# A change to a kernel

A Trainium2 kernel in Tile. Each change is traced through the code before it is run; then its result is given, and at the end why.

## The inputs

From the reference program:

~~~python
D_MODEL = 1024
BATCH = 1
SEQ = 256
DEPTH = 2
CHUNK = 64
Q_BLOCK = 128
N_A_LAYERS = (DEPTH + 1) // 2
N_B_LAYERS = DEPTH - N_A_LAYERS
A_HEADS = 16
A_HEAD_DIM = D_MODEL // A_HEADS
B_HEADS = 16
NOPE_DIM = 64
ROPE_DIM = 32
V_DIM = 64
Q_RANK = 768
KV_RANK = 256
ROPE_THETA = 10000.0
N_EXPERTS = 16
N_GROUPS = 4
EXPERTS_PER_GROUP = N_EXPERTS // N_GROUPS
GROUP_SCORE_TOP = 2
TOP_K = 2
D_EXPERT = 512
EPS = 1e-6
DEPTH_2 = 4
N_MIXERS = 3
N_RET = (DEPTH_2 + 2) // 3
N_MOBA = (DEPTH_2 + 1) // 3
N_DIFF = DEPTH_2 // 3
RET_HEADS = 4
RET_DK = D_MODEL // RET_HEADS
RET_DV = 2 * RET_DK
RET_CHUNK = 128
ROPE_BASE = 10000.0
ATTN_HEADS = 16
HEAD_DIM = D_MODEL // ATTN_HEADS
MOBA_BLOCK = 256
MOBA_TOPK = 3
MOBA_Q_CHUNK = 16
DIFF_HEADS = ATTN_HEADS // 2
DIFF_V_DIM = 2 * HEAD_DIM
ATTN_Q_BLOCK = 128
REL_BUCKETS = 32
REL_MAX_EXACT = REL_BUCKETS // 2
REL_MAX_DISTANCE = 1024
D_FF = 4 * D_MODEL
NEG = -1e30
_drawn_inputs = setup_inputs
def setup_inputs(seed=0):
    out = dict(first_inputs(seed))
    for name, value in second_inputs(seed + 1).items():
        if name != "x":
            out[name + "_2"] = value
    return out
def setup_inputs(seed=0):
    import zlib
    import numpy as np
    out = dict(_drawn_inputs(seed))
    spreads = {}
    factors = {'b_norm_g': 8.0,
     'b_q_norm_g': 8.0,
     'moba_q_norm_2': 8.0,
     'moba_k_norm_2': 8.0,
     'diff_q_norm_2': 8.0,
     'diff_k_norm_2': 8.0,
     'diff_subln_2': 22.395}
    for name, (base, spread) in spreads.items():
        noise = np.random.default_rng([zlib.crc32(name.encode()), seed]).standard_normal(out[name].shape)
        drawn = base * np.exp(spread * noise) if base else spread * noise
        out[name] = __import__('jax').numpy.asarray(drawn.astype(out[name].dtype))
    for name, factor in factors.items():
        out[name] = (out[name] * factor).astype(out[name].dtype)
    return out
~~~

## The kernel

This version passes the check below. Parts that the changes do not touch are left out, as marked.

~~~python
import math
from contextlib import ExitStack, contextmanager, nullcontext
import numpy as np
import concourse.bass as bass
import concourse.tile as tile
from concourse import mybir
from concourse._compat import with_exitstack
F32 = mybir.dt.float32
F32R = mybir.dt.float32r
BF = mybir.dt.bfloat16
I32 = mybir.dt.int32
AF = mybir.ActivationFunctionType
OP = mybir.AluOpType
AX = mybir.AxisListType
PSUM = bass.MemoryType.PSUM
D = 1024
S = 256
NT = S // 128
# ... lines 19 to 21 left out
RAW = 5
BOTH = (True, True)
HM = 3
# ... lines 25 to 40 stand in the diff
    ident = np.eye(128, dtype=f)
    inv = f(10000.0) ** (-np.arange(0, 256, 2, dtype=f) / f(256))
    ang = (np.arange(S, dtype=f)[:, None] * inv[None, :].astype(f)).astype(f)
# ... lines 44 to 72 left out
    return {"ident": ident, "ret": ret, "first": first, "narrow": narrow,
            "sel": sel.reshape(16, 2048)}
class Net:
    def __init__(self, ctx, tc, I, C, out):
        self.ctx, self.tc, self.nc, self.I, self.out = ctx, tc, tc.nc, I, out
        nc = self.nc
# ... lines 79 to 85 stand in the diff
        self.raw = e(tc.tile_pool(name="raw", bufs=RAW))
        self.hl = e(tc.tile_pool(name="hl", bufs=HL))
        self.part = UNIT // 2
        self.hp = e(tc.tile_pool(name="hp", bufs=1))
        self.cm = e(tc.tile_pool(name="cm", bufs=2))
        self.sm = e(tc.tile_pool(name="sm", bufs=3))
        self.c = self.one.tile([128, 8], F32, name="c")
        nc.sync.dma_start(self.c, I["c"].rearrange("b (k p) -> p (b k)", p=128))
        self.ident = self.one.tile([128, 128], F32, name="ident")
        nc.sync.dma_start(self.ident, C["ident"])
        self.C = C
        self.x = self.one.tile([128, NT, D], F32, name="x")
        self.r = self.one.tile([128, NT], F32, name="rx")
        self.diag = self.one.tile([128, NT, 128], F32, name="diag")
        self.jk = e(tc.tile_pool(name="jk", bufs=1))
        self.pending = None
    def bank(self, tag):
        return self.ps.tile([128, 512], F32, name="%s__%s_" % (tag, self.ph), tag=tag, bufs=self.banks[tag])
    def pacc(self):
        return self.bank("acc")
    def ppj(self):
        return self.bank("pj")
    def pat(self):
        return self.bank("at")
    def psc(self):
        return self.bank("sc")
    def load(self, ap, k, n):
        raw = self.raw.tile([128, UNIT], F32, name="raw", tag="raw")
# ... lines 114 to 120 stand in the diff
        r = self.load(ap, k, n).rearrange("p k n -> p (k n)")
        wh, wl = [], []
        step = max(1, self.part // n)
        for k0 in range(0, k, step):
            m = min(step, k - k0)
# ... lines 126 to 137 stand in the diff
        return wh, wl
    def rows(self, w, k0, kn, c0, cn):
        return w[k0 * 128:(k0 + kn) * 128, c0:c0 + cn].rearrange("(k p) n -> p k n", p=128)
    def tok_mm(self, ps, hT, tok, unit, kn, k0, first, last):
# ... lines 142 to 144 left out
        t = slice(tok * 128, tok * 128 + 128)
        for k in range(kn):
            mm(ps, hi[:, k0 + k, t], wh[k], start=first and k == 0, stop=False)
            mm(ps, hi[:, k0 + k, t], wl[k], start=False, stop=False)
            mm(ps, lo[:, k0 + k, t], wh[k], start=False, stop=last and k == kn - 1)
    def feat_mm(self, ps, hT, unit, kn, c0, cn=128):
# ... lines 151 to 153 left out
        c = slice(c0, c0 + cn)
# ... lines 155 to 158 left out
    def acc_mm(self, acc, aT, units, first, last):
# ... lines 160 to 162 left out
        for tok in range(NT):
# ... lines 164 to 174 left out
    def to_T(self, src, dst, k0, tok, n=4, gain=None, diag=None):
        nc = self.nc
        hi, lo = dst
        ps = self.pat()
# ... lines 179 to 185 left out
            t = self.cm.tile([128, 512], F32, name="xg", tag="xg")[:, :n * 128].rearrange("p (k t) -> p k t", k=n)
# ... lines 187 to 200 left out
    def phase(self, name, **banks):
        self.ph = name.replace("_", "")
        self.banks = banks or dict(acc=4, pj=2, at=2)
        with self.tc.tile_pool(name=name, bufs=2, reuse_waits="tile") as p, \
                self.tc.tile_pool(name=name + "_ps", bufs=1, space=PSUM, reuse_waits="tile") as ps:
# ... lines 206 to 210 left out
        self.nc.scalar.dma_start(g, bass.AP(tensor=ap_row.tensor, offset=ap_row.offset, ap=[[0, 128], [1, n]]))
        return g
    def rsqrt(self, v, n):
# ... lines 214 to 221 left out
        cols = [slice(i, i + 1) for i in range(n)] if n <= 2 else []
# ... lines 223 to 230 left out
    def rstd(self, srcs, n):
        nc = self.nc
        c = len(srcs)
        m = max(len(s) for s in srcs)
        ss = self.sm.tile([128, c, m], F32, name="ss", tag="ss%d_%d" % (c, m))
        for i, pieces in enumerate(srcs):
# ... lines 237 to 243 stand in the diff
        else:
            nc.vector.tensor_scalar(v, ss[:, :, 0], EPS, None, op0=OP.add)
        return self.rsqrt(v, c)
    def prenorm(self, gain):
        x = self.x
        hT = self.new_hT()
        diag = self.pending
        if diag is not None:
            g = self.sm.tile([128, 8], F32, name="gfg", tag="gfg")
            self.nc.vector.tensor_tensor(g, gain, self.column("final_norm_g", 0), OP.mult)
            gain = g
        for tok in range(NT):
            for half in range(2):
                self.to_T(x[:, tok, half * 512:half * 512 + 512], hT, half * 4, tok, gain=gain[:, half * 4:half * 4 + 4],
                          diag=None if diag is None else diag[:, tok, :])
        if diag is not None:
            self.final_norm()
        r = self.rstd([[x[:, tok, 0:512], x[:, tok, 512:1024]] for tok in range(NT)], D)
        return hT, r
    def add_x(self, acc, scale=None):
        nc, x = self.nc, self.x
        for tok in range(NT):
            for half in range(2):
                xs = x[:, tok, half * 512:half * 512 + 512]
                if scale is None:
                    i = nc.vector.tensor_tensor(xs, acc[tok][half], xs, OP.add)
# ... lines 270 to 276 stand in the diff
        done = 0
        for g in range(n):
            aTs[g] = mix(g, *cur)
            if g + 1 < n:
                cur = proj(g + 1)
            last = g - lag if g + 1 < n else n - 2
            while done <= last:
# ... lines 284 to 286 left out
    def heads(self, proj, mix, wo, gate=None):
# ... lines 288 to 290 left out
        def add(xs, ps, g):
            if gate is not None:
# ... lines 293 to 299 stand in the diff
            if g < 3:
                cur = proj(g + 1)
            self.spare()
        if gate is not None:
            gate = self.gate(gate)
        for j in range(4):
            u = self.unit(self.rows(wo, 0, 6, j * 256, 256), 6, 256)
# ... lines 307 to 309 left out
            c = slice(j * 256, j * 256 + 256)
            add(x[:, :, c], ps.rearrange("p (t n) -> p t n", t=NT),
                None if gate is None else gate[:, None, c].to_broadcast([128, NT, 256]))
            self.spare()
        if gate is not None:
            warm = self.sm.tile([128, 1], F32, name="warm", tag="warm")
            nc.scalar.activation(warm, aT[0][:, 7, S - 1:S].bitcast(F32), AF.Sigmoid)
        wh, wl = self.unit(self.rows(wo, 6, 2, 0, 1024), 2, 1024)
        for tok in range(NT):
            for half in range(2):
                c = slice(half * 512, half * 512 + 512)
# ... lines 321 to 329 left out
    def _mlp(self, i):
# ... lines 331 to 335 left out
        acc = self.new_acc()
        def up(c):
            aT = self.new_aT()
            for j in range(2):
# ... lines 340 to 347 left out
                nc.scalar.copy(h, rl)
                nc.vector.tensor_tensor(aT[1][:, 2 * j:2 * j + 2, :].rearrange("p k t -> p (k t)"), rl,
                                        h.bitcast(F32), OP.subtract)
            return aT
        def down(c, aT):
            us = [self.unit(self.rows(wd, c * 4 + 2 * j, 2, 0, 1024), 2, 1024) for j in range(2)]
            self.acc_mm(acc, aT, us, c == 0, c == 7)
        def up_tok():
            aT = self.new_aT()
            us = [self.unit(self.rows(wu, 0, 8, j * 256, 256), 8, 256) for j in range(2)]
# ... lines 358 to 365 left out
            return aT
        prev = up_tok()
# ... lines 368 to 373 stand in the diff
        with self.phase("ret%d" % i):
            self._retention(i, j)
    def _retention(self, i, j):
# ... lines 377 to 381 left out
        hT, r = self.prenorm(self.column("norm1_2", i * D))
        w, wo = self.I["ret_w_in_2"][j], self.I["ret_w_out_2"][j]
        acc = self.new_acc()
        def rotary(c0):
            u = self.unit(self.rows(w, 0, 8, c0, 256), 8, 256)
# ... lines 387 to 393 left out
            nc.vector.tensor_tensor(a, pv, cos[:, None, :].to_broadcast([128, 2, S]), OP.mult)
            nc.vector.tensor_tensor(b, pv, sin[:, None, :].to_broadcast([128, 2, S]), OP.mult)
# ... lines 396 to 398 left out
        def proj(h):
            v = self.wk.tile([128, NT, 512], F32, name="rv", tag="rv")
            g = self.wk.tile([128, NT, 512], F32, name="rg", tag="rg")
            for kind, c0 in (("v", 2048 + h * 512), ("g", 4096 + h * 512)):
                us = [self.unit(self.rows(w, 4 * m, 4, c0, 512), 4, 512) for m in range(2)]
                pss = [self.ppj() for _ in range(NT)]
                for tok in range(NT):
# ... lines 406 to 409 left out
                    else:
                        nc.scalar.activation(g[:, tok], pss[tok], AF.Silu, scale=r[:, tok:tok + 1])
# ... lines 412 to 414 left out
        def mix(h, q, k, v, g):
            ps = self.pat()
# ... lines 417 to 426 left out
            for tok in range(NT):
                po = self.pat()
                nc.tensor.matmul(po, sd[:, tok * 128:tok * 128 + 128], v[:, 0], start=True, stop=tok == 0)
                if tok:
                    nc.tensor.matmul(po, sd[:, 256:384], v[:, 1], start=False, stop=True)
# ... lines 432 to 441 stand in the diff
                og = self.wk.tile([128, 512], F32, name="og", tag="og")
                nc.vector.scalar_tensor_tensor(og, po, rr, g[:, tok], op0=OP.mult, op1=OP.mult)
                self.to_T(og, aT, 0, tok)
            return aT
        def out(h, aT):
            us = [self.unit(self.rows(wo, h * 4 + 2 * m, 2, 0, 1024), 2, 1024) for m in range(2)]
            self.acc_mm(acc, aT, us, h == 0, h == 3)
        self.pipeline(proj, mix, out)
        self.add_x(acc)
    def probs(self, q, k, bias, qb, scale=1.0):
# ... lines 452 to 482 left out
    def attend(self, q, k, v, bias, qb, scale=1.0):
# ... lines 484 to 492 left out
        po = self.pat()
        for (h, kb, _), t in zip(blocks, pT):
            nc.tensor.matmul(po[:, h * 64:h * 64 + 64], t, v(kb, h), start=kb == 0, stop=kb == nb - 1)
        nc.vector.tensor_tensor(o.rearrange("p (h d) -> p h d", d=64),
                                po[:, :256].rearrange("p (h d) -> p h d", d=64),
                                rs.rearrange("p m s -> p (m s)")[:, :, None].to_broadcast([128, 4, 64]), OP.mult)
        return o
    def make_bias(self):
        nc = self.nc
        n = self.mods.tile([32, 768], F32, name="narrow", tag="gate", bufs=1)
        nc.scalar.dma_start(n, self.C["narrow"][:, 0:768])
        self.dist = nc.dram_tensor("bias_by_distance", (16, 384), F32, kind="Internal").ap()
        self.bias = nc.dram_tensor("bias_rows", (16, 128, 385), F32, kind="Internal").ap()
        rb = self.wk.tile([32, 16], F32, name="rb", tag="rb")
        nc.scalar.dma_start(rb, self.I["rel_bias_2"])
        ps = self.pat()
        nc.tensor.matmul(ps[:16, :384], rb, n[:, 0:384], start=True, stop=True)
# ... lines 510 to 521 stand in the diff
                                            ap=[[384, 128], [128 * 385, 4], [1, 256]]))
        return t
    def head_gain(self, ap, factor):
# ... lines 525 to 534 left out
    def _attn_layer(self, i, kind):
# ... lines 536 to 555 left out
        def proj(g):
# ... lines 557 to 559 left out
            bias = self.load_bias(g)
            ss = self.sm.tile([128, NT, 8], F32, name="qss", tag="qss")
            pss = []
            for tok in range(NT):
# ... lines 564 to 566 left out
                sq = self.wk.tile([128, 512], F32, name="sq", tag="sq")
# ... lines 568 to 593 left out
        def mix(g, aT, qT, kT, v, bias):
# ... lines 595 to 600 left out
            for qb in range(NT):
                nb = qb + 1
                if diff:
# ... lines 604 to 611 left out
                    po = self.pat()
# ... lines 613 to 616 left out
                    ss = self.sm.tile([128, 2], F32, name="dss", tag="dss")
                    for dh in range(2):
                        junk = self.jk.tile([128, 512], F32, name="junk", tag="junk")
                        nc.scalar.activation(junk[:, :128], po[:, dh * 128:dh * 128 + 128], AF.Square,
                                             accum_out=ss[:, dh:dh + 1])
# ... lines 622 to 631 left out
    def prepare(self):
        nc, I = self.nc, self.I
        nc.scalar.activation(self.c, self.c, AF.Silu)
        rows = self.mods.tile([128, 1024], F32, name="vrows", tag="gate", bufs=1)[:, 0:256].rearrange("p (j q) -> p j q", j=2)
        at = 0
        self.col = {}
        for j, names in enumerate((("b_mod", "kv_b_mod"),
# ... lines 639 to 641 left out
            for name in names:
                v = I[name]
                n = v.shape[0] * (v.shape[1] if len(v.shape) > 1 else 1) // 128
                v = v.rearrange("l (j q) -> (l j) q", q=128) if len(v.shape) > 1 else v.rearrange("(j q) -> j q", q=128)
                nc.sync.dma_start(rows[at:at + n, j, :], v)
                self.col[name] = j, at
                at += n
            self.col[j] = at
        self.cols = self.one.tile([128, 2, 128], F32, name="vcols", tag="vcols")
        ps = self.pat()
        for j in range(2):
            n = self.col[j]
            nc.tensor.transpose(ps[:, j * 128:j * 128 + n], rows[0:n, j, :], self.ident[0:n, 0:n])
            nc.vector.tensor_copy(self.cols[:, j, 0:n], ps[:, j * 128:j * 128 + n])
        f = self.b1.tile([128, 641], F32, name="first", tag="first")
        nc.scalar.dma_start(f, self.C["first"])
        self.tri, self.stri, self.causal, self.chunk = [f[:, k * 128:k * 128 + 128] for k in range(4)]
        self.slot, self.fold, self.slotp = f[:, 512:576], f[:, 576:640], f[:, 640:641]
        self.identb = self.b1.tile([16, 16], BF, name="identb", tag="identb")
# ... lines 661 to 666 stand in the diff
        nc.scalar.dma_start(pi, I["positions"].rearrange("b (t p) -> p (b t)", p=128))
        pf = self.b1.tile([128, NT], F32, name="pf", tag="pf")
        nc.vector.tensor_copy(pf, pi)
        inv = self.b1.tile([128, 16], F32, name="inv", tag="inv")
        nc.scalar.dma_start(inv, bass.AP(tensor=self.C["narrow"].tensor, offset=self.C["narrow"].offset + 768,
                                         ap=[[0, 128], [1, 16]]))
        ang = self.b1.tile([128, NT, 16], F32, name="ang", tag="ang")
        n = self.b1.tile([128, NT, 16], F32, name="angn", tag="angn")
# ... lines 675 to 678 left out
        nc.vector.tensor_scalar(n, n, big, None, op0=OP.subtract)
# ... lines 680 to 684 left out
        s = self.b1.tile([128, NT, 16], F32, name="hs", tag="hs")
        nc.scalar.activation(s, ang, AF.Sin, scale=0.5)
# ... lines 687 to 689 left out
        self.rc = self.b1.tile([128, NT, 2, 16], F32, name="rc", tag="rc")
        self.rsn = self.b1.tile([128, NT, 2, 16], F32, name="rsn", tag="rsn")
# ... lines 692 to 695 left out
    def column(self, name, k0, n=8):
        j, at = self.col[name]
        return self.cols[:, j, at + k0 // 128:at + k0 // 128 + n]
    def mod(self, w, c0, bias, gain=None):
        nc = self.nc
        self.nmod += 1
# ... lines 702 to 736 stand in the diff
        nc.vector.tensor_copy(row, ps[0:8, 0:128])
        g = self.mods.tile([128, D], F32, name="gate", tag="gate", bufs=1)
        for half in range(2):
            ps = self.pat()
            for k in range(4):
                kk = half * 4 + k
                nc.tensor.matmul(ps[:, k * 128:k * 128 + 128], self.ident[0:8, kk:kk + 1].to_broadcast([8, 128]), row,
# ... lines 744 to 749 stand in the diff
        for _ in range(len(self.queue) if n is None else min(n, len(self.queue))):
            self.queue.pop(0)()
        if not self.queue:
            self.finish()
    def split_mod(self, hi, lo, ps, A, SH, k, both=False):
        nc = self.nc
        t = self.mods.tile([128, S], F32, name="hm", tag="hm", bufs=HM)
        if len(hi.shape) == 3:
            t = t.rearrange("p (a b) -> p a b", a=hi.shape[1])
        nc.scalar.activation(hi, ps, AF.Identity, bias=SH[:, k:k + 1], scale=A[:, k:k + 1])
        if both:
            nc.scalar.activation(t, ps, AF.Identity, bias=SH[:, k:k + 1], scale=A[:, k:k + 1])
        else:
            nc.vector.tensor_scalar(t, ps, A[:, k:k + 1], SH[:, k:k + 1], op0=OP.mult, op1=OP.add)
        nc.vector.tensor_tensor(lo, t, hi.bitcast(F32), OP.subtract)
    def norm_x(self):
        nc, x = self.nc, self.x
# ... lines 767 to 773 stand in the diff
        hT = hT or self.new_hT()
        banks = [] if banks is None else banks
        for k0 in range(0, 8, 2):
            if len(banks) <= k0 // 2:
                ps = self.pat()
                banks.append(ps)
                for k in range(2):
                    for tok in range(NT):
                        nc.tensor.matmul(ps[:, k * 256 + tok * 128:k * 256 + tok * 128 + 128],
                                         x[:, tok, (k0 + k) * 128:(k0 + k) * 128 + 128], diag[:, tok, :],
                                         start=True, stop=True)
            ps = banks[k0 // 2]
            for k in range(2):
# ... lines 787 to 800 stand in the diff
    def _forgetting(self, A, SH, G):
        nc, I = self.nc, self.I
# ... lines 803 to 805 left out
        nc.scalar.dma_start(wf, self.rows(w, 0, 8, 3072, 16))
# ... lines 807 to 809 left out
        nc.vector.tensor_tensor(both, self.ident[0:48, 0:16], self.ident[0:48, 32:48], OP.add)
        lf = self.wk.tile([128, NT, 48], F32, name="lf", tag="lf", bufs=1)
        nc.vector.memset(lf, 0.0)
        def forget():
            ws = self.wk.tile([128, 8, 32], F32R, name="ws", tag="ws", bufs=1)
            nc.scalar.copy(ws[:, :, 0:16], wf)
            nc.vector.tensor_tensor(ws[:, :, 16:32], wf, ws[:, :, 0:16].bitcast(F32), OP.subtract)
            ps = self.pat()
# ... lines 818 to 821 left out
            zt = self.cm.tile([128, 512], F32, name="xg", tag="xg")[0:32, 0:S]
# ... lines 823 to 844 left out
        def decay(g):
            b0 = self.wk.tile([128, 4, 128], F32, name="b0", tag="b0")
            b1 = self.wk.tile([128, 4, S], F32, name="b1", tag="b1")
# ... lines 848 to 898 left out
    def latent(self, kvA, kvSH, A, SH, G):
        with self.tc.tile_pool(name="lat", bufs=1, reuse_waits="tile") as keep:
# ... lines 901 to 914 left out
        for tok in range(NT):
# ... lines 916 to 931 left out
        for tok in range(NT):
# ... lines 933 to 939 left out
        ps = self.ppj()
        for tok in range(NT):
# ... lines 942 to 945 left out
        for tok in range(NT):
# ... lines 947 to 949 left out
    def _latent_heads(self, cqT, ckvT, rq, rkv, kr, G):
# ... lines 951 to 955 left out
        def proj(g):
# ... lines 957 to 960 left out
            def finish(src, dst, tok):
                pt = self.pat()
                for h in range(4):
                    nc.tensor.transpose(pt[0:96, h * 128:h * 128 + 128], src[:, h, :], self.ident)
                nc.scalar.copy(dst[:, :, tok * 128:tok * 128 + 128],
                               pt[0:96, :].rearrange("p (h t) -> p h t", h=4))
# ... lines 967 to 996 left out
    CAP = 64
# ... lines 998 to 1001 left out
        for tok in range(NT):
# ... lines 1003 to 1010 left out
        for tok in range(NT):
# ... lines 1012 to 1014 left out
        for tok in range(NT):
# ... lines 1016 to 1027 left out
                    xn = self.cm.tile([128, 512], F32, name="xg", tag="xg")
# ... lines 1029 to 1063 left out
    def router(self, layer, A, SH):
# ... lines 1065 to 1069 left out
        nc.scalar.dma_start(rb, bass.AP(tensor=v.tensor, offset=v.offset, ap=[[0, 128], [1, 16]]))
        rwA = self.b1.tile([128, 8, 16], F32, name="rwA", tag="rwA")
        nc.vector.tensor_tensor(rwA, rw, A[:, :, None].to_broadcast([128, 8, 16]), OP.mult)
        rsh = self.b1.tile([128, 16], F32, name="rsh", tag="rsh")
        ps = self.pat()
        for k in range(8):
            nc.tensor.matmul(ps[:, 0:16], SH[:, k:k + 1].to_broadcast([128, 128]), rw[:, k, :], start=k == 0, stop=k == 7)
        nc.vector.tensor_copy(rsh, ps[:, 0:16])
        AS = self.b1.tile([128, 2, 8], F32, name="AS", tag="AS%d" % layer)
        ps, pc = self.pat(), self.pat()
        row = self.cm.tile([128, 512], F32, name="xg", tag="xg")[0:8, 0:256]
        for j, v in enumerate((A, SH)):
            nc.tensor.transpose(ps[0:8, j * 128:j * 128 + 128], v, self.ident)
        nc.vector.tensor_copy(row, ps[0:8, 0:256])
        for j in range(2):
            for q in range(4):
                for k in range(4):
                    nc.tensor.matmul(pc[32 * q:32 * q + 32, j * 8 + k * 2:j * 8 + k * 2 + 2],
                                     row[:, j * 128:j * 128 + 128].rearrange("c (p k) -> c k p", k=4)[:, k, :],
                                     self.ident[0:8, 0:8].rearrange("c (m q) -> c q m", m=2)[:, q, :], start=True, stop=True)
        nc.vector.tensor_copy(AS.rearrange("p j (m k) -> p j k m", m=2), pc[:, 0:16].rearrange("p (j k m) -> p j k m", j=2, m=2))
        return rwA, rb, rsh, AS
    def moe(self, layer, G, router):
# ... lines 1093 to 1104 stand in the diff
        r = self.rstd([[x[:, tok, 0:512], x[:, tok, 512:1024]] for tok in range(NT)], D)
        outer = self.wk
        pre = ExitStack()
        self.wk = pre.enter_context(self.tc.tile_pool(name="moe_route", bufs=2, reuse_waits="tile"))
        wg, wu, wd = I["exp_w_gate"][layer], I["exp_w_up"][layer], I["exp_w_down"][layer]
        top, comb_ = self.route(outer, r, hh, hl, *router)
        gA, gSH = router[3][:, 0], router[3][:, 1]
        top = top.rearrange("p (t g) i -> p t (g i)", t=NT)
        ps = self.pat()
        nc.tensor.matmul(ps[:, 0:16], self.stri, top[:, 0, :], start=True, stop=True)
        nc.tensor.matmul(ps[:, 16:32], self.stri, top[:, 1, :], start=True, stop=False)
        nc.tensor.matmul(ps[:, 16:32], self.ones, top[:, 0, :], start=False, stop=True)
        for tok in range(NT):
            nc.tensor.matmul(ps[0:1, 32:48], self.ones[:, 0:1], top[:, tok, :], start=tok == 0, stop=tok == 1)
        comb = outer.tile([128, NT, 16], F32, name="combk", tag="combk", bufs=1)
        nc.vector.tensor_copy(comb, comb_)
        most = self.sm.tile([1, 1], I32, name="most", tag="most", bufs=2)
        nc.vector.tensor_reduce(most, ps[0:1, 32:48], AX.X, OP.max)
# ... lines 1123 to 1125 left out
        over = self.sm.tile([128, NT, 16], F32, name="over", tag="over", bufs=1)
        nc.vector.scalar_tensor_tensor(over, pos, float(CAP) + 0.5, comb, op0=OP.is_gt, op1=OP.mult)
        ps = self.pat()
        for tok in range(NT):
# ... lines 1130 to 1133 left out
        self.wk = outer
        mm = nc.tensor.matmul
        def gather(g, bank=self.pat):
            oh = self.wk.tile([128, NT, 4, CAP], F32R, name="oh", tag="oh", bufs=1)
            xg = self.wk.tile([128, 8, 4, CAP], F32, name="xgt", tag="xgt")
            back = self.wk.tile([128, 4, S], F32R, name="back", tag="back")
            cs = self.wk.tile([128, 4], F32, name="cs", tag="cs")
# ... lines 1141 to 1195 left out
        def up(e, res):
            xg = sent[e // 4][0]
# ... lines 1198 to 1207 left out
            nc.scalar.copy(t.rearrange("c (j k p) -> c j k p", j=2, k=2), ps.rearrange("c (j p k) -> c j k p", j=2, k=2))
            res.append(t)
            yield
        def act(gu):
            ps = self.pat()
            pv = ps.rearrange("p (f j c) -> p f j c", j=2, f=4)
            for f in range(4):
                nc.tensor.transpose(ps[:, f * 128:f * 128 + 128], gu[:, f * 128:f * 128 + 128], self.ident)
# ... lines 1216 to 1219 left out
        def down(e, sg):
            ps = self.pat()
            ws = fetch(near(wd[e], 0, 2), 2, 1024) + fetch(near(wd[e], 2, 2), 2, 1024)
            for f in range(4):
                for half in range(2):
                    mm(ps[half * CAP:half * CAP + CAP, :], sg[:, f, :], ws[f][:, half * 512:half * 512 + 512],
# ... lines 1226 to 1233 stand in the diff
            for tok in range(NT):
                for j in range(2):
                    for half in range(2):
                        c = slice(half * CAP, half * CAP + CAP)
                        mm(acc[tok][half], back[c, e % 4, tok * 128:tok * 128 + 128], dv[j][c, :],
# ... lines 1239 to 1241 left out
        last = next(steps)
        with self.tc.issue_after(last.ins):
            for _ in steps:
                pass
            cur = []
# ... lines 1247 to 1252 stand in the diff
                steps = gather(e // 4 + 1)
            nxt = []
            ups = up(e + 1, nxt) if e + 1 < 16 else iter(())
            next(ups, None)
            sg = act(cur[0])
            next(steps, None)
            next(ups, None)
            if dv is not None:
# ... lines 1261 to 1274 stand in the diff
              self.wk.tile([128, 8, S], F32R, name="oTl", tag="oTl", bufs=1))
        for k in range(8):
            ps = self.pat()
            for tok in range(NT):
                for j, src in enumerate((hh, hl)):
                    nc.tensor.matmul(ps[:, tok * 128:tok * 128 + 128], src[:, tok, k * 128:k * 128 + 128].bitcast(F32),
                                     self.ident, start=j == 0, stop=j == 1)
            self.split_mod(hT[0][:, k, :], hT[1][:, k, :], ps[:, 0:256], A, SH, k)
        cols = nc.dram_tensor("over_%d" % layer, (16, 128, NT), F32, kind="Internal").ap()
        for tok in range(NT):
            nc.sync.dma_start(cols[:, :, tok].rearrange("e p -> p e"), over[:, tok, :])
        keep = self.raw, self.hl, self.part
        one = ExitStack()
        self.raw = self.hl = one.enter_context(self.tc.tile_pool(name="over_w%d" % layer, bufs=1))
        self.part = UNIT
        wg, wu, wd = I["exp_w_gate"][layer], I["exp_w_up"][layer], I["exp_w_down"][layer]
        with self.tc.For_i(0, 16, 1) as e:
            col = self.wk.tile([128, NT], F32, name="col", tag="col", bufs=1)
            nc.sync.dma_start(col, cols[bass.ds(e, 1)].rearrange("o p t -> p (o t)"))
            def rows(w, k0, kn, c0, cn):
                v = w[bass.ds(e, 1), k0 * 128:(k0 + kn) * 128, c0:c0 + cn]
                return v.rearrange("o (k p) n -> p (o k) n", p=128)
# ... lines 1297 to 1313 left out
            acc = self.new_acc()
# ... lines 1315 to 1324 left out
        self.raw, self.hl, self.part = keep
    def final_norm(self):
        nc, x = self.nc, self.x
        v = self.I["final_norm_g"]
        gf = self.wk.tile([128, NT, 512], F32, name="gf", tag="rv").rearrange("p a b -> p (a b)")
        nc.sync.dma_start(gf, bass.AP(tensor=v.tensor, offset=v.offset, ap=[[0, 128], [1, D]]))
        for tok in range(NT):
            nc.vector.scalar_tensor_tensor(x[:, tok], x[:, tok], self.r[:, tok:tok + 1], gf, op0=OP.mult, op1=OP.mult)
        self.pending = None
    def first_block(self):
        I = self.I
        with self.tc.tile_pool(name="b1", bufs=1) as b1, \
                self.tc.tile_pool(name="mods", bufs=2) as mods:
            self.b1, self.mods = b1, mods
            self.queue, self.plan = [], []
            self.finish = lambda: None
            self.nmod = 0
            self.plan = list(PLAN0)
            def layer(i, j, gain=None):
                return self.mod(I["w_mod"][i], j * D, self.column("b_mod", (6 * i + j) * D), gain)
            with self.phase("start"):
                self.prepare()
                self.norm_x()
# ... lines 1348 to 1354 stand in the diff
            def rope():
                with self.tc.issue_after(self.mark):
                    self.rope()
            def router(i):
                self.finish()
                spot.append(self.router(i, A1, SH1))
            G = layer(0, 2)
            SH1 = layer(0, 3)
            A1 = layer(0, 4, gain=ffn[0])
            self.queue.append(lambda: router(0))
            spot = []
            self.queue.append(rope)
            G1 = layer(0, 5)
            kSH = self.mod(I["kv_w_mod"], 0, self.column("kv_b_mod", 0))
            kA = self.mod(I["kv_w_mod"], D, self.column("kv_b_mod", D), self.column("kv_norm_g", 0))
            SH2 = layer(1, 0)
            A2 = layer(1, 1, gain=self.column("b_norm_g", 0))
            self.forgetting(A, SH, G)
            self.moe(0, G1, spot[0])
            SH, A = SH2, A2
            self.left = len(self.queue)
            G = layer(1, 2)
# ... lines 1377 to 1404 left out
def kernel(**inputs):
# ... lines 1406 to 1409 left out
    def take(name, a):
        a = np.ascontiguousarray(a)
        arrays[f"in_{name}_dram"] = a
        return nc.dram_tensor(f"in_{name}_dram", a.shape, mybir.dt.from_np(a.dtype), kind="ExternalInput").ap()
# ... lines 1414 to 1420 left out
~~~

## The check

Each version is built for the chip and then run in the instruction-level simulator with its race detector on. The run must end, and the outputs must be finite and agree with the reference within bounds. A version can fail by a data race, a semaphore race, a deadlock, NaN or inf, wrong values, a read of memory that it has not written, or a refusal by the build. The simulator fills memory that was never written with NaN and refuses most reads of bytes that still belong to an earlier tile. Tile gives a tile its slot at its first write; tiles of one tag take their slots in the order in which the code first writes them, while other ready work may be reordered; a deadlock over slots is found when the kernel is built.

## Change 1, to the kernel above

~~~diff
--- before.py
+++ after.py
@@ -25,16 +25,15 @@
 LX = 1
 RA = 3
 GU = 2
-GE = 4
-HOLD = dict(ret0=2, mlp0=2, mlp1=2, mlp2=2, mlp3=2, moba=4)
-SPL = {'fgt': (1, 0)}
+HOLD = dict(ret0=0, latpre=0, mlp0=2, mlp1=2, mlp2=2, mlp3=2, moba=4)
+SPL = {}
 HL = 6
 WX = 2
 HOMES = "rhrhxhrhrhxhr"
 MF = {5: 1, 13: 1, 14: 1, 15: 1}
 BOTHL = (True, False)
 PLAN0 = [2, 1, 1, 1, 3, 1, 3, 1, 2, 0, 2, 1, 2, 1, 0, 0, 1, 3, 1, 0]
-PLAN1 = [1, 1, 1, 3, 0, 0, 2, 0, 1, 1, 1, 1, 0, 2, 0, 2]
+PLAN1 = [1, 1, 1, 3, 0, 0, 2, 0, 1, 1, 1, 1, 0, 2, 0, 3]
 def shape_constants():
     f = np.float32
     p = np.arange(128)
@@ -79,7 +78,7 @@
         e = ctx.enter_context
         self.ph = "pre"
         self.nu = self.nsplit = 0
-        self.last = None
+        self.last = ()
         self.queue, self.plan = [], []
         self.finish = lambda: None
         self.one = e(tc.tile_pool(name="one", bufs=1))
@@ -114,7 +113,7 @@
         rv = raw[:, :k * n].rearrange("p (k n) -> p k n", k=k)
         aps = [ap] if len(ap.shape) == 3 else [ap[:, m] for m in range(ap.shape[1])]
         for m, a in enumerate(aps):
-            self.nc.sync.dma_start(rv[:, m * a.shape[1]:(m + 1) * a.shape[1]], a)
+            self.loaded = self.nc.sync.dma_start(rv[:, m * a.shape[1]:(m + 1) * a.shape[1]], a).ins
         return rv
     def unit(self, ap, k, n):
         nc = self.nc
@@ -126,12 +125,15 @@
             h = self.hl.tile([128, self.part], F32R, name="wh", tag="wh")
             l = self.hl.tile([128, self.part], F32R, name="wl", tag="wl")
             p = r[:, k0 * n:(k0 + m) * n]
-            nc.scalar.copy(h[:, :m * n], p)
             self.nu += 1
             sh = SPL.get(self.ph, ())
             eng = nc.gpsimd if sh and self.nu % sh[0] in sh[1:] else nc.vector
             self.nsplit += 1
-            with self.tc.issue_after(self.last) if self.last and self.nsplit > HOLD.get(self.ph, 99) else nullcontext():
+            hold = self.last if self.nsplit > HOLD.get(self.ph, 99) else ()
+            with ExitStack() as e:
+                for i in hold:
+                    e.enter_context(self.tc.issue_after(i))
+                nc.scalar.copy(h[:, :m * n], p)
                 eng.tensor_tensor(l[:, :m * n], p, h[:, :m * n].bitcast(F32), OP.subtract)
             wh += [h[:, i * n:i * n + n] for i in range(m)]
             wl += [l[:, i * n:i * n + n] for i in range(m)]
@@ -237,7 +239,7 @@
             for j, p in enumerate(pieces):
                 junk = self.jk.tile([128, 512], F32, name="junk", tag="junk")
                 w = p.shape[-1]
-                nc.scalar.activation(junk[:, :w], p, AF.Square, scale=n ** -0.5, accum_out=ss[:, i, j:j + 1])
+                self.sq = nc.scalar.activation(junk[:, :w], p, AF.Square, scale=n ** -0.5, accum_out=ss[:, i, j:j + 1]).ins
         v = self.sm.tile([128, c], F32, name="var", tag="var%d" % c)
         if m == 2:
             nc.vector.scalar_tensor_tensor(v, ss[:, :, 0], EPS, ss[:, :, 1], op0=OP.add, op1=OP.add)
@@ -270,7 +272,7 @@
                 else:
                     i = nc.vector.scalar_tensor_tensor(xs, acc[tok][half], scale[:, tok:tok + 1], xs,
                                                        op0=OP.mult, op1=OP.add)
-        self.last = i.ins
+        self.last = (i.ins,)
     def pipeline(self, proj, mix, out, n=4, lag=2):
         cur = proj(0)
         aTs = {}
@@ -293,7 +295,7 @@
                 t = self.cm.tile([128, 512], F32, name="xg", tag="xg").rearrange("p (t n) -> p t n", t=xs.shape[1])
                 nc.vector.tensor_tensor(t, ps, g, OP.mult)
                 ps = t
-            self.last = nc.vector.tensor_tensor(xs, ps, xs, OP.add).ins
+            self.last = (nc.vector.tensor_tensor(xs, ps, xs, OP.add).ins,)
         cur = proj(0)
         for g in range(4):
             mix(g, aT, *cur)
@@ -368,6 +370,9 @@
         for c in range(8):
             nxt = up(c + 1) if c + 1 < 8 else None
             down(c, prev)
+            if i == 0:
+                with self.tc.issue_after(self.loaded):
+                    self.spread_bias(c)
             prev = nxt
         self.add_x(acc, r2)
     def retention(self, i, j):
@@ -432,10 +437,7 @@
                 rt = r[:, tok:tok + 1]
                 ss = self.sm.tile([128, 1], F32, name="oss", tag="oss")
                 junk = self.jk.tile([128, 512], F32, name="junk", tag="junk")
-                mid = nc.scalar.activation(junk, po, AF.Square, scale=rt, accum_out=ss)
-                if i == 0 and h == 1 and tok == 0:
-                    with self.tc.issue_after(mid.ins):
-                        self.spread_bias()
+                nc.scalar.activation(junk, po, AF.Square, scale=rt, accum_out=ss)
                 nc.vector.tensor_scalar(ss, ss, 1.0 / 512, EPS, op0=OP.mult, op1=OP.add)
                 rr = self.rsqrt(ss, 1)
                 nc.vector.tensor_tensor(rr, rr, rt, OP.mult)
@@ -510,12 +512,10 @@
         r = self.wk.tile([16, 384], F32, name="bd", tag="bd")
         nc.vector.tensor_tensor(r, ps[:16, :384], n[:16, 384:768], OP.add)
         nc.scalar.dma_start(self.dist, r)
-    def spread_bias(self):
+    def spread_bias(self, g):
         d = self.dist
-        for g in range(4):
-            self.nc.scalar.dma_start(self.bias[4 * g:4 * g + 4, :, 0:384],
-                                     bass.AP(tensor=d.tensor, offset=d.offset + g * 4 * 384,
-                                             ap=[[384, 4], [0, 128], [1, 384]]))
+        self.nc.sync.dma_start(self.bias[2 * g:2 * g + 2, :, 0:384],
+                               bass.AP(tensor=d.tensor, offset=d.offset + g * 2 * 384, ap=[[384, 2], [0, 128], [1, 384]]))
     def load_bias(self, g):
         t = self.wk.tile([128, 4, 256], F32, name="bias", tag="bias", bufs=3)
         self.nc.scalar.dma_start(t, bass.AP(tensor=self.bias.tensor, offset=self.bias.offset + g * 4 * 128 * 385 + 127,
@@ -661,6 +661,10 @@
         nc.vector.tensor_copy(self.identb, self.ident[0:16, 0:16])
         self.ones = self.b1.tile([128, 128], F32, name="ones", tag="ones")
         nc.vector.memset(self.ones, 1.0)
+        self.pick = self.b1.tile([128, 2], F32, name="pick", tag="pick")
+        nc.vector.memset(self.pick, 0.0)
+        for j in range(4):
+            nc.vector.memset(self.pick[32 * j:32 * j + 1, j % 2:j % 2 + 1], 1.0)
     def rope(self):
         nc, I = self.nc, self.I
         pi = self.b1.tile([128, NT], I32, name="pi", tag="pi")
@@ -702,35 +706,53 @@
         col = self.b1.tile([128, 8], F32, name="mod", tag="mod%d" % self.nmod)
         spot = {}
         def step(u):
-            half = u // 2
-            r = self.load(self.rows(w, u % 2 * 4, 4, c0 + half * 512, 512), 4, 512)
-            if u % 2 == 0:
-                spot["acc"] = self.mods.tile([128, 512], F32, name="macc", tag="macc")
+            side = self.ph == "start"
+            r = self.load(self.rows(w, 2 * u, 2, c0, 1024), 2, 1024)
+            if u == 0:
+                spot["acc"] = self.mods.tile([128, 1024], F32, name="macc", tag="macc")
             acc = spot["acc"]
-            for k in range(4):
-                kk = u % 2 * 4 + k
-                if kk == 0:
-                    i = nc.vector.tensor_scalar(acc, r[:, k, :], self.c[:, 0:1], None, op0=OP.mult)
+            if side:
+                ps = self.pat()
+                for k in range(2):
+                    for half in range(2):
+                        j = 32 * (2 * k + half)
+                        nc.tensor.matmul(ps[j:j + 32, :], self.c[:, 2 * u + k:2 * u + k + 1].to_broadcast([128, 32]),
+                                         r[:, k, half * 512:half * 512 + 512], start=True, stop=True)
+                if u == 0:
+                    i = nc.vector.tensor_copy(acc[:, 0:512], ps)
                 else:
-                    i = nc.vector.scalar_tensor_tensor(acc, r[:, k, :], self.c[:, kk:kk + 1], acc, op0=OP.mult,
-                                                       op1=OP.add)
+                    i = nc.vector.tensor_tensor(acc[:, 0:512], ps, acc[:, 0:512], OP.add)
+            else:
+                for k in range(2):
+                    kk = 2 * u + k
+                    if kk == 0:
+                        i = nc.vector.tensor_scalar(acc, r[:, k, :], self.c[:, 0:1], None, op0=OP.mult)
+                    else:
+                        i = nc.vector.scalar_tensor_tensor(acc, r[:, k, :], self.c[:, kk:kk + 1], acc, op0=OP.mult,
+                                                           op1=OP.add)
             with self.tc.issue_after(i.ins):
                 self.finish()
-            if u % 2:
-                self.finish = lambda: total(acc, slice(4 * half, 4 * half + 4))
-        def total(acc, c):
+            if u == 3:
+                self.finish = lambda: total(acc, side)
+        def total(acc, side):
             self.finish = lambda: None
             ps = self.pat()
-            for f in range(4):
-                nc.tensor.matmul(ps[:, f:f + 1], acc[:, f * 128:f * 128 + 128], self.ones[:, 0:1], start=True, stop=True)
-            self.mark = nc.vector.tensor_tensor(col[:, c], ps[:, 0:4], bias[:, c], OP.add).ins
+            for f in range(8):
+                if side:
+                    nc.tensor.matmul(ps[:, f:f + 1], acc[:, f % 4 * 128:f % 4 * 128 + 128],
+                                     self.pick[:, f // 4:f // 4 + 1], start=True, stop=True)
+                else:
+                    nc.tensor.matmul(ps[:, f:f + 1], acc[:, f * 128:f * 128 + 128], self.ones[:, 0:1], start=True,
+                                     stop=True)
+            self.mark = nc.vector.tensor_tensor(col, ps[:, 0:8], bias, OP.add).ins
             if gain is not None:
-                nc.vector.scalar_tensor_tensor(col[:, c], col[:, c], 1.0, gain[:, c], op0=OP.add, op1=OP.mult)
+                nc.vector.scalar_tensor_tensor(col, col, 1.0, gain, op0=OP.add, op1=OP.mult)
         self.queue += [lambda u=u: step(u) for u in range(4)]
         return col
-    def gate(self, col):
-        nc = self.nc
-        self.finish()
+    def gate(self, col, finish=True):
+        nc = self.nc
+        if finish:
+            self.finish()
         ps = self.pat()
         nc.tensor.transpose(ps[0:8, 0:128], col, self.ident)
         row = self.cm.tile([128, 512], F32, name="xg", tag="xg")[0:8, 0:128]
@@ -744,6 +766,22 @@
                                  start=True, stop=True)
             nc.scalar.copy(g[:, half * 512:half * 512 + 512], ps)
         return g
+    def gate_halves(self, col):
+        nc = self.nc
+        self.finish()
+        ps = self.pat()
+        nc.tensor.transpose(ps[0:8, 0:128], col, self.ident)
+        row = self.cm.tile([128, 512], F32, name="xg", tag="xg")[0:8, 0:128]
+        nc.vector.tensor_copy(row, ps[0:8, 0:128])
+        g = self.mods.tile([128, D], F32, name="gate", tag="gate", bufs=1)[:, 0:512]
+        ps = self.pat()
+        for half in range(2):
+            for k in range(4):
+                kk = half * 4 + k
+                nc.tensor.matmul(ps[half * 64:half * 64 + 64, k * 128:k * 128 + 128],
+                                 self.ident[0:8, kk:kk + 1].to_broadcast([8, 64]), row, start=True, stop=True)
+        nc.scalar.copy(g, ps)
+        return g
     def spare(self):
         self.fill(self.plan.pop(0) if self.plan else 0)
     def fill(self, n=None):
@@ -767,7 +805,8 @@
         r = self.rstd([[x[:, tok, 0:512], x[:, tok, 512:1024]] for tok in range(NT)], D)
         nc.vector.tensor_copy(self.r, r)
         for tok in range(NT):
-            nc.vector.tensor_scalar(self.diag[:, tok, :], self.ident, r[:, tok:tok + 1], None, op0=OP.mult)
+            i = nc.vector.tensor_scalar(self.diag[:, tok, :], self.ident, r[:, tok:tok + 1], None, op0=OP.mult)
+        self.last = (i.ins, self.sq)
     def modnorm(self, A, SH, both=(True, True), banks=None, hT=None):
         nc, x, diag = self.nc, self.x, self.diag
         self.finish()
@@ -787,14 +826,6 @@
                 self.split_mod(hT[0][:, k0 + k, :], hT[1][:, k0 + k, :], ps[:, k * 256:k * 256 + 256], A, SH, k0 + k,
                                both[k])
         return hT
-    def add_gated(self, acc, G):
-        nc, x = self.nc, self.x
-        for tok in range(NT):
-            for half in range(2):
-                c = slice(half * 512, half * 512 + 512)
-                t = self.cm.tile([128, 512], F32, name="xg", tag="xg")
-                nc.vector.tensor_tensor(t, acc[tok][half], G[:, c], OP.mult)
-                self.last = nc.vector.tensor_tensor(x[:, tok, c], x[:, tok, c], t, OP.add).ins
     def forgetting(self, A, SH, G):
         with self.phase("fgt", sc=4, pj=2, at=2):
             self._forgetting(A, SH, G)
@@ -1093,12 +1124,14 @@
         nc = self.nc
         hh, hl = [t.rearrange("p k t -> p (k t)").rearrange("p (t d) -> p t d", t=NT) for t in self.new_hT()]
         with self.phase("moe%d" % layer):
-            over, most, G = self._moe(layer, G, router, hh, hl)
+            over, most = self._moe(layer, G, router, hh, hl)
             n = nc.values_load(most, min_val=0, max_val=S)
+            last = self.last
         with self.tc.If(n > self.CAP, preferred_fallthrough_block=False):
             with self.phase("over%d" % layer):
-                self._overflow(layer, router[3][:, 0], router[3][:, 1], G, hh, hl, over)
+                self._overflow(layer, router[3][:, 0], router[3][:, 1], self.gate(G, False), hh, hl, over)
                 self.norm_x()
+        self.last = last
     def _moe(self, layer, G, router, hh, hl):
         nc, I, x = self.nc, self.I, self.x
         CAP = self.CAP
@@ -1226,8 +1259,10 @@
                        start=f == 0, stop=f == 3)
             dv = [self.wk.tile([128, 512], F32R, name="dv", tag="dv%d" % j) for j in range(2)]
             cs = sent[e // 4][2][:, e % 4:e % 4 + 1]
-            nc.scalar.mul(dv[0], ps, cs)
-            nc.vector.scalar_tensor_tensor(dv[1], ps, cs, dv[0].bitcast(F32), op0=OP.mult, op1=OP.subtract)
+            t = self.wk.tile([128, 512], F32, name="dg", tag="dg", bufs=1)
+            nc.vector.scalar_tensor_tensor(t, ps, cs, gates, op0=OP.mult, op1=OP.mult)
+            nc.scalar.copy(dv[0], t)
+            nc.vector.tensor_tensor(dv[1], t, dv[0].bitcast(F32), OP.subtract)
             return dv
         def put_back(e, dv):
             back = sent[e // 4][1]
@@ -1247,6 +1282,7 @@
             for _ in up(0, cur):
                 pass
         acc = self.new_acc()
+        gates = self.gate_halves(G)
         dv = None
         for e in range(16):
             if e % 4 == 0 and e < 12:
@@ -1261,14 +1297,12 @@
                 put_back(e - 1, dv)
             next(steps, None)
             dv = down(e, sg)
-            if e == GE:
-                G = self.gate(G)
             self.fill(MF.get(e, 0))
             cur = nxt
         put_back(15, dv)
-        self.add_gated(acc, G)
+        self.add_x(acc)
         self.norm_x()
-        return over, most, G
+        return over, most
     def _overflow(self, layer, A, SH, G, hh, hl, over):
         nc, I, x = self.nc, self.I, self.x
         hT = (self.wk.tile([128, 8, S], F32R, name="oTh", tag="oTh", bufs=1),
@@ -1348,7 +1382,6 @@
                 ffn = [self.column("ffn_norm_g", i * D) for i in range(2)]
                 SH = layer(0, 0)
                 A = layer(0, 1, self.column("a_norm_g", 0))
-                self.queue = [self.queue[i] for i in (0, 1, 4, 5, 2, 3, 6, 7)]
                 self.fill()
                 self.make_bias()
                 self.finish()
~~~

### Trace

1. Hunks in order.
- Constants: `GE` removed, `HOLD` gains `latpre=0` and its `ret0` goes from 2 to 0, `SPL` is empty, the last `PLAN1` entry becomes 3.
- `self.last` becomes a tuple; `load` records `self.loaded`; `rstd` records `self.sq`.
- `unit`: the ScalarE copy moves inside the `issue_after` contexts.
- `_mlp`: `spread_bias(c)` is called for `i == 0`; the call in `_retention` is removed.
- `spread_bias(g)`: one sync DMA of 2 heads, DRAM `dist` to DRAM `bias`.
- `prepare`: new tile `pick` [128, 2] with five memsets.
- `mod`: full-width loads, `macc` [128, 1024], a matmul path in phase "start" using tag "at", one `total` per column set.
- `gate(col, finish)`, and new `gate_halves` on tag "gate", `bufs=1`.
- `norm_x` sets `self.last`; `add_gated` is removed.
- `moe`, `_moe`: gate applied in `down` through tile `dg`; `gate` re-run inside the `If`.
- `first_block`: the queue reordering is removed.

2. Side path of `step`. The load is `self.rows(w, 2 * u, 2, c0, 1024)`: 2 × 1024 = 2048 elements, equal to the old 4 × 512, so it fits `raw`. Trips u = 0..3 cover row blocks 0-1, 2-3, 4-5, 6-7. For (k, half) = (0,0), (0,1), (1,0), (1,1), j = 0, 32, 64, 96. Each matmul has K = 128, a [128, 32] broadcast stationary operand and 512 columns. Do the four `start=True` writes into one bank clear each other? The Trainium skill, "PSUM — Partial Sum Buffer", states that the zero region is the bank times the quadrants written, and that different column tiles may share a bank; it warns against different row tiles, and all four operands start at partition 0. Each matmul is a complete group. Output at partition 96 already appears in `router` as `pc[32 * q:32 * q + 32, ...]` with q = 3, and fp32 broadcast stationaries appear there too. All 128 partitions × 512 columns are written before `tensor_copy(acc[:, 0:512], ps)`.

3. `total` on the side path. After u = 3, quadrant 0 of `acc` holds half 0 from even blocks, quadrant 1 half 1 even, quadrant 2 half 0 odd, quadrant 3 half 1 odd. `pick` has 1.0 at (0,0), (32,1), (64,0), (96,1). For f = 0, `acc[:, 0:128]` against `pick[:, 0:1]` sums partitions 0 and 64: features 0-127. For f = 5, `acc[:, 128:256]` against `pick[:, 1:2]` sums partitions 32 and 96: features 640-767 = 5 × 128 onward. Only `acc[:, 0:512]` is read, since `f % 4 * 128` tops out at 384, so the unwritten upper half stays unread. `pick` is fully written by `memset(self.pick, 0.0)`; the one-partition memsets start at 0, 32, 64, 96, in `prepare`, which runs first.

4. Can one column set mix both paths? `side` is evaluated per step. In "start" the queue holds the 8 steps of `SH` and `A`; `self.fill()` runs all of them and calls `finish` when the queue is empty, still in the indentation of the phase. Every later `mod` is queued after the phase, so its steps all take the vector path, which writes all 1024 columns at kk = 0.

5. `finish` chain and `macc` slots. `SH` step 3 sets `finish`; `A` step 0 allocates the second `macc` slot (`mods` has `bufs=2`) and then calls `self.finish()`, which reads the first. A third `acc` is first written only after `total` of the first was traced. No slot cycle forms. The `issue_after(i.ins)` edge points to a vector instruction writing another slot, which does not depend on the older `total`.

6. Timing of column readiness. Each `mod` still queues 4 steps, but columns 0-3 are now written after step 3 instead of step 1. Does a reader take the early half? `gate`, `router(i)` and `modnorm` call `self.finish()` and read all 8 columns, so they needed step 3 before as well. `self.mark` for `rope` is set by the `finish` inside `router(0)`, queued just before it.

7. `gate_halves(G)` now runs before the expert loop instead of at e = 4. Layer 0: the queue is G, SH1, A1 (12), router, rope, G1 (4), so G1 is complete after 18 pops. `PLAN0` sums to 2+1+1+1+3+1+3+1+2+0+2+1+2+1+0+0+1+3+1+0 = 26, and `router(0)` (pop 13) must precede `self.moe(0, G1, spot[0])`. Old `MF` fills start at e = 5, after the old `gate` at e = 4, so no loop fill fed G1 in the passing code; only `spare` calls between `new_acc` and e = 4 could have, and the printed loop lines show none. The same argument holds for layer 1, where `PLAN1` now sums to 17 instead of 16. The layer 1 queue lines are left out.

8. Values of the gate. `ps[half * 64:half * 64 + 64, k * 128:...]` receives row kk = half × 4 + k broadcast over 64 partitions: partitions 0-63 hold features 0-511, partitions 64-127 hold 512-1023. `down` writes `ps[half * CAP:half * CAP + CAP, :]` from `ws[f][:, half * 512:...]` with CAP = 64, the same layout. The operands `ident[0:8]` and `row` start at partition 0, one row tile. `t = ps * cs * gates` has one PSUM input; `dv[0]`, `dv[1]` are its high and low parts. `put_back` contracts over slots, so a per-feature gate commutes with it, and `add_x(acc)` adds ungated. `nc.scalar.copy(g, ps)` reads a fully written bank.

9. Tag "gate" with `bufs=1`. `gates` is live from before e = 0 to `down(15)`. Fills in the loop run `mod` steps, which use `macc` and `mod%d`; `router` uses `b1` and `cm`. No printed line takes "gate" in that span. The previous holder, the `heads` gate, has finished its readers. Inside the `If`, `self.gate(G, False)` allocates a new "gate" tile from the outer pool after the last reader of `gates`. `finish=False` keeps a pending `total` out of the conditional block. `moe` now passes the column `G`, which `gate` expects. Whether the builder accepts outer-pool allocations inside an `If` rests partly on `norm_x`, which takes `jk` and `sm` tiles there.

10. `issue_after` targets. `self.last = last` restores instructions traced outside the `If`. Holds point to `add_x` or `norm_x` instructions of the previous phase. With `ret0=0` and `latpre=0` every weight split waits behind them; those instructions need no weight split of the later phase. For mlp and moba the target is a vector instruction, so the ScalarE copy gains no edge. The last readers of the earlier phase's `hl` and `raw` tiles are traced before the target.

11. `spread_bias`. c = 0..7 writes heads 0-1 through 14-15, source offsets 0 to 7 × 768 = 5376, last byte index 6143 of 16 × 384 = 6144. The zero step is on the source. Disjoint destinations, traced after `make_bias`. Readers are `load_bias` in the attention layers, which follow `mlp0`: `_retention(0)` precedes it, and `HOLD` names `mlp0`..`mlp3`, so `i == 0` occurs. The DRAM dependency is tracked through the same tensors, with the writer now on the sync queue. The calling order is left out.

12. Space. `macc` grows by 2 slots × 2048 B = 4096 B per partition, `dg` adds 2048 B in the moe pool, `pick` 8 B padded. The total cannot be formed from the printed lines. PSUM use stays within tag "at", one live bank per step.

13. Weighing. No printed line gives a certain fault. The remaining risks are SBUF space (about 6 KiB more in the moe phase), the "gate" allocation inside the `If`, and G of layer 1 being complete earlier. The riskiest new access is the read of the half-written `acc` on the side path, closed by `acc[:, f % 4 * 128:f % 4 * 128 + 128]`. The forecast is a pass.

Verdict before the run: it passes the check (chance of passing: 69 in 100).

### Result

The version passed the check. It also gave the right result on a Trainium2 chip.

## Why change 1 passed

A near version read memory that it had not written, or went out of bounds:

~~~text
RuntimeError: Attempt to read data for sbuf tensor mod_262 (id: 47) accessed memory that's uninitialized
~~~

From that version to this one:

~~~diff
--- before.py
+++ after.py
@@ -750,7 +750,8 @@
         self.queue += [lambda u=u: step(u) for u in range(4)]
         return col
-    def gate(self, col):
-        nc = self.nc
-        self.finish()
+    def gate(self, col, finish=True):
+        nc = self.nc
+        if finish:
+            self.finish()
         ps = self.pat()
         nc.tensor.transpose(ps[0:8, 0:128], col, self.ident)
@@ -1129,5 +1130,5 @@
         with self.tc.If(n > self.CAP, preferred_fallthrough_block=False):
             with self.phase("over%d" % layer):
-                self._overflow(layer, router[3][:, 0], router[3][:, 1], self.gate(G), hh, hl, over)
+                self._overflow(layer, router[3][:, 0], router[3][:, 1], self.gate(G, False), hh, hl, over)
                 self.norm_x()
         self.last = last
~~~

The weakest place is the new call to `gate` inside `tc.If(n > self.CAP, ...)`. `self.finish` can hold a pending `total(acc, side)`, and `total` is the only writer of a `mod` tile: `nc.vector.tensor_tensor(col, ps[:, 0:8], bias, OP.add)`. It also sets `self.finish = lambda: None` while the kernel is traced, so a pending `total` is emitted once, at the place of the first call.

In the near version `self.gate(G)` calls `self.finish()` inside the `If`. A `total` left pending by the fills in the expert loop, `self.fill(MF.get(e, 0))`, is then emitted only in the overflow branch. When that branch is skipped, the column is never written, and a later reader outside finds it empty. That fits the message, a read of uninitialized `mod_262`. Which column it is, the message does not say; likely one whose step `u == 3` was the last pop of the loop, and likely the branch was skipped.

The passing line is `self.gate(G, False)` with `if finish: self.finish()`. The pending `total` waits for a `finish` outside the branch. `G` itself is already complete before the loop, where `gate_halves(G)` reads it. The rule comes from the code: work deferred through `self.finish` must be emitted on the path that always runs. The old kernel was safe because it called `gate` at `e == GE`, outside the `If`.

The trace in hindsight. Step 9 decided it: "`finish=False` keeps a pending `total` out of the conditional block". Step 13 named a different access as the riskiest.

Step 11 is false in "last byte index 6143": 6143 is the last element index of 16 × 384 = 6144 fp32 elements; the last byte is 24575.

Step 10 is false in "Holds point to `add_x` or `norm_x` instructions": `add` in `heads` also sets `self.last`, with `self.last = (nc.vector.tensor_tensor(xs, ps, xs, OP.add).ins,)`. That target is a vector instruction too, so the conclusion about the ScalarE copy stands.

Step 7 rested on left-out lines for the `spare` calls and the layer 1 queue. Step 11 rested on a left-out calling order for `mlp0` and `load_bias`, and step 12 could form no total.

The pass settles the three doubts of step 13: SBUF space, the "gate" tile inside the `If` at build, and `G` of layer 1 being complete before `gate_halves`.

To carry over. When a change moves a helper call into a runtime `If`, check whether the helper flushes deferred work held in trace-time state such as `self.finish`, and whether anything outside the branch reads what that work writes.
